# A change to a kernel

A Trainium2 kernel in Tile. Each change is traced through the code before it is run; then its result is given, and at the end why.

## The inputs

From the reference program:

~~~python
D_MODEL = 1024
BATCH = 1
SEQ = 1024
DEPTH = 1
D_MIX = D_MODEL
D_SGU = D_MIX // 2
SGU_GROUPS = 4
SGU_GROUP_DIM = D_SGU // SGU_GROUPS
CHUNK = 128
N_HEADS = 8
HEAD_DIM = (D_MIX - D_SGU) // N_HEADS
N_KV_HEADS = 2
GQA_GROUP = N_HEADS // N_KV_HEADS
ROT_DIM = HEAD_DIM // 4
ROPE_THETA = 500000.0
IDX_HEADS = 8
IDX_DIM = 64
TOPK_MAX = 256
Q_BLOCK = 128
D_FF = 4 * D_MODEL
EPS = 1e-6
COL_SIZES = (D_SGU, D_SGU,
             N_HEADS * HEAD_DIM,
             N_KV_HEADS * HEAD_DIM,
             N_KV_HEADS * HEAD_DIM,
             IDX_HEADS * IDX_DIM,
             IDX_DIM,
             IDX_HEADS)
D_IN = sum(COL_SIZES)
kernel_name = "hybrid_sgu_dsa_block"
_first_inputs = setup_inputs
_narrow_inputs = setup_inputs
~~~

The reference program's inputs, by name, type and shape:

~~~text
x: float32 [1, 1024, 1024]
c: float32 [1, 1024]
positions: int32 [1, 1024]
w_ada: float32 [1, 1024, 6144]
b_ada: float32 [1, 6144]
g_pre_mix: float32 [1, 1024]
w_in: float32 [1, 1024, 2376]
g_sgu_v: float32 [1, 512]
w_spatial: float32 [1, 4, 128, 128]
b_spatial: float32 [1, 4, 128]
g_out_sgu: float32 [1, 512]
g_out_attn: float32 [1, 512]
w_out: float32 [1, 1024, 1024]
g_post_mix: float32 [1, 1024]
g_pre_ffn: float32 [1, 1024]
w_ff1: float32 [1, 1024, 4096]
w_ff2: float32 [1, 4096, 1024]
g_post_ffn: float32 [1, 1024]
~~~

## The kernel

This version passes the check below. Parts that the changes do not touch are left out, as marked.

~~~python
import math
from contextlib import ExitStack
import concourse.bass as bass
import concourse.tile as tile
from concourse import mybir
from concourse._compat import with_exitstack
from concourse.masks import make_identity
F32 = mybir.dt.float32
F32R = mybir.dt.float32r
BF = mybir.dt.bfloat16
I32 = mybir.dt.int32
I16 = mybir.dt.int16
U16 = mybir.dt.uint16
AF = mybir.ActivationFunctionType
OP = mybir.AluOpType
PSUM = bass.MemoryType.PSUM
P = 128
S = 1024
D = 1024
NB = 8
KD = 8
DFF = 4096
EPS = 1e-6
TOPK = 256
NEG = -3.0e38
BIG = float(2.0 ** 100)
SGN = -2147483648
INV_FREQ = [float.fromhex(h) for h in (
    "0x1.0000000000000p+0", "0x1.8d275e0000000p-3", "0x1.3411900000000p-5", "0x1.ddee9c0000000p-8",
    "0x1.72ba440000000p-10", "0x1.1f91f00000000p-12", "0x1.be21880000000p-15", "0x1.5a0f4e0000000p-17")]
C_U, C_V, C_Q, C_K, C_VAL, C_QI, C_KI = 0, 512, 1024, 1536, 1664, 1792, 2304
@with_exitstack
def trunk(ctx, tc, x, c, positions, w_ada, b_ada, g_pre_mix, w_in, g_sgu_v, w_spatial, b_spatial,
          g_out_sgu, g_out_attn, w_out, g_post_mix, g_pre_ffn, w_ff1, w_ff2, g_post_ffn, out):
    nc = tc.nc
    V, A, G, T = nc.vector, nc.scalar, nc.gpsimd, nc.tensor
# ... lines 37 to 40 left out
    def nm(s):
        uid[0] += 1
        return f"{s}_{uid[0]}"
    def bcast_rows(src, n, parts=P):
        return bass.AP(tensor=src.tensor, offset=src.offset, ap=[[0, parts], [1, n]])
    def rows(src, r0, n):
        return bass.AP(tensor=src.tensor, offset=src.offset + r0 * P, ap=[[P, n], [1, P]])
    cst = ctx.enter_context(tc.tile_pool(name="cst", bufs=1))
    hm = ctx.enter_context(tc.tile_pool(name="hm", bufs=2))
    wp = ctx.enter_context(tc.tile_pool(name="wp", bufs=12))
    rp = ctx.enter_context(tc.tile_pool(name="rp", bufs=2))
    ps = ctx.enter_context(tc.tile_pool(name="ps", bufs=2, space=PSUM))
    def p_mm():
        return ps.tile([P, 512], F32, tag="mm", name=nm("mm"))
    def p_tr():
        return ps.tile([P, 512], F32, tag="tr", name=nm("tr"), bufs=3)
    def p_lg():
        return ps.tile([P, 512], F32, tag="lg", name=nm("lg"), bufs=3)
    def ct(shape, dt, name):
        return cst.tile(shape, dt, tag=name, name=name)
    def push(name, side="left"):
        st = ExitStack()
        return st, st.enter_context(tc.tile_pool(name=name, bufs=1, side=side, reuse_waits="tile"))
    def stage(n):
        tc.cur_priority = n * 100000
    def after(ins, prev):
        if prev is not None:
            tc.add_manual_dep(ins.ins, prev.ins.name,
                              mybir.DependencyInfo(mybir.DependencyClass.NoSync, mybir.DependencyReason.DATA),
                              reason="in this order")
# ... lines 71 to 77 left out
    def rstd_of(dst, ss, n):
        w = ss.shape[-1]
        V.tensor_scalar(dst, ss, 1.0 / n, EPS, op0=OP.mult, op1=OP.add)
        G.tensor_tensor(dst, dst, mhalf[:, :w], op=OP.pow)
    mid_stack, mid = push("mid")
    KS = mid.tile([P, 2, S], F32R, name="KS")
    VV = mid.tile([P, NB, 2, P], F32R, name="VV")
    boff = [P * (b * (b + 1) // 2) for b in range(NB)]
    soff = {b: boff[b] - boff[2] for b in range(2, NB)}
    o0_dram = nc.dram_tensor("o0_scratch", [S, 512], F32, kind="Internal").ap()
    ya_dram = nc.dram_tensor("ya_scratch", [S, 512], F32, kind="Internal").ap()
    b_stack, bp = push("bp", "right")
    BI = bp.tile([P, P * 36], BF, name="BI")
    k_stack, kp = push("kp", "right")
    KI = kp.tile([P, S], F32R, name="KI")
    t0_stack, t0 = push("t0")
    crow = t0.tile([8, P], F32, name="crow")
    nc.scalar.dma_start(crow, rows(c, 0, 8))
    NR = 92
    rtile = t0.tile([NR, P], F32, name="rtile")
    posr = t0.tile([8, P], I32, name="posr")
    XT = {}
    def load_x(j):
        XT[j] = wp.tile([P, D], F32, tag="w", name=nm("x"))
        nc.sync.dma_start(XT[j], x2d[j * P:(j + 1) * P, :])
    ADB = [hm.tile([P, KD, 2, 512], F32, tag="hm", name=nm("ada")) for _ in range(2)]
    def load_ada(h, ks):
        for k in ks:
            nc.sync.dma_start(ADB[h][:, k], w_ada[k * P:(k + 1) * P, :2048].rearrange(
                "p (g n) -> p g n", g=2)[:, :, h * 512:h * 512 + 512])
# ... lines 108 to 130 left out
    def ada_cols(dst, acc):
        p = p_mm()
        for e in range(8):
            T.matmul(p[:, e:e + 1], acc[:, e * P:(e + 1) * P], ones, start=True, stop=True)
        V.tensor_copy(dst, p[:, :8])
# ... lines 136 to 138 left out
    PEK = (0, 2)
    def ada_first(h):
        ks = slice(4 * h, 4 * h + 4)
        p = p_lg()
        acc = t0.tile([P, 1024], F32, tag="adacc", name=nm("adacc"), bufs=2)
        tile_of = [ADB[h][:, k].rearrange("p g n -> p (g n)") for k in range(KD)]
        np_ = PEK[h]
        for k in range(np_, KD):
            if k == np_:
                V.tensor_scalar(acc, tile_of[k], cact[:, k:k + 1], None, op0=OP.mult)
            else:
                V.scalar_tensor_tensor(acc, tile_of[k], cact[:, k:k + 1], acc, op0=OP.mult, op1=OP.add)
        src = [(tile_of[k], cact[:, k:k + 1]) for k in range(np_)] + [(acc, ones)]
        first = None
        for i, (t, r) in enumerate(src):
            for e in range(8):
                mm = T.matmul(p[:, e:e + 1], t[:, e * P:(e + 1) * P], r, start=i + e == 0,
                              stop=i == len(src) - 1 and e == 7)
                if first is not None:
                    after(mm, first)
                else:
                    first = mm
        m = mod1[:, :, ks]
# ... lines 162 to 165 left out
    def load_w(src, k0, parts, scale=None, nk=2, vec=False, tile_of=None):
        n = sum(q[2] for q in parts)
        r = rp.tile([P, nk, 512], F32, tag="raw", name=nm("raw"))
        for at, col, w in parts:
            nc.sync.dma_start(r[:, :, at:at + w],
                              src[k0 * P:(k0 + nk) * P, col:col + w].rearrange("(k p) n -> p k n", p=P))
        res = []
        for i in range(nk):
            t = tile_of(k0 + i) if tile_of else wp.tile([P, 2, 512], F32R, tag="w", name=nm("w"))
            split_w(t[:, 0, :n], t[:, 1, :n], r[:, i, :n], None if scale is None else scale[:, k0 + i:k0 + i + 1], vec)
            res.append(t)
        return res
    def split_w(hi, lo, r, scale, vec=False):
        if scale is None:
            if vec:
                V.tensor_copy(hi, r)
            else:
                A.activation(hi, r, AF.Copy)
            G.tensor_tensor(lo, r, hi.bitcast(F32), op=OP.subtract)
        else:
            A.activation(hi, r, AF.Copy, scale=scale)
            V.scalar_tensor_tensor(lo, r, scale, hi.bitcast(F32), op0=OP.mult, op1=OP.subtract)
    def w_chunk(src, parts, scale=None, vec=False, tile_of=None):
        res = []
        for k0 in range(0, KD, 2):
            res += load_w(src, k0, parts, scale, vec=vec, tile_of=tile_of)
        return res
    CS = ct([P, 2, 8, 16], F32, "CS")
    def rotary():
# ... lines 195 to 198 left out
        ang = t0.tile([P, 8, 8], F32, name="ang")
        for f in range(8):
            V.tensor_scalar(ang[:, :, f], pp[:, :8], INV_FREQ[f], None, op0=OP.mult)
        MAGIC = 1.5 * 2.0 ** 23
        c1, c2 = 6.28125, 2029.0 / 2.0 ** 20
        c3 = 2 * math.pi - c1 - c2
        for i, (turn, add) in enumerate(((0.25, math.pi / 2), (0.0, 0.0))):
            n_ = t0.tile([P, 64], F32, tag="rn", name=nm("n"), bufs=1)
# ... lines 207 to 210 left out
            r_ = t0.tile([P, 64], F32, tag="rr", name=nm("r"), bufs=1)
# ... lines 212 to 220 left out
    xT = [t0.tile([P, KD, 512], F32, tag="xT", name=nm("xT"), bufs=2) for _ in range(2)]
    hT = [hm.tile([P, 2, KD, 512], F32R, tag="hm", name=nm("hT")) for _ in range(2)]
    ssx = ct([P, 8], F32, "ssx")
    rsx = ct([P, 8], F32, "rsx")
    def pre_norm(j):
        xt = XT[j]
        jk = t0.tile([P, 1024], BF, tag="jk", name=nm("jk"), bufs=1)
# ... lines 228 to 230 left out
        for half in range(2):
# ... lines 232 to 236 left out
            if j < 4 or half == 0:
                A.activation(dst, p.rearrange("p (k t) -> p k t", k=4), AF.Copy)
            else:
                V.tensor_copy(dst, p.rearrange("p (k t) -> p k t", k=4))
    def modulate(hh, ks=range(KD), tok=slice(0, 512)):
        for k in ks:
            g, sh = G1[:, k:k + 1], SH1[:, k:k + 1]
            f = t0.tile([P, 512], F32, tag="hf", name=nm("hf"), bufs=2)[:, :tok.stop - tok.start]
            V.tensor_scalar(f, xT[hh][:, k, tok], g, sh, op0=OP.mult, op1=OP.add)
            hi = hT[hh][:, 0, k, tok]
            A.activation(hi, xT[hh][:, k, tok], AF.Identity, scale=g, bias=sh)
            (G if k % 4 in (1, 3) else V).tensor_tensor(hT[hh][:, 1, k, tok], f, hi.bitcast(F32), op=OP.subtract)
    def proj(p, j, wt, n, ks=range(KD)):
        h, t = hT[j // 4], (j % 4) * P
        first = None
        for k in ks:
            lh, ll = h[:, 0, k, t:t + P], h[:, 1, k, t:t + P]
            mm = T.matmul(p[:, :n], lh, wt[k][:, 0, :n], start=k == 0, stop=False)
            first = first or mm
            T.matmul(p[:, :n], lh, wt[k][:, 1, :n], start=False, stop=False)
            T.matmul(p[:, :n], ll, wt[k][:, 0, :n], start=False, stop=k == KD - 1)
        return first
    def rope(t, j, nh, pool):
        q = t.rearrange("p (h e) -> p h e", h=nh)[:, :, 0:16]
        a = pool.tile([P, 8, 16], F32, tag="ropea", name=nm("ra"), bufs=1)[:, :nh]
        b = pool.tile([P, 8, 16], F32, tag="ropeb", name=nm("rb"), bufs=1)[:, :nh]
        cb = CS[:, 0, j, None, :].to_broadcast([P, nh, 16])
        sb = CS[:, 1, j, None, :].to_broadcast([P, nh, 16])
        G.tensor_tensor(a, q, cb, op=OP.mult)
        G.tensor_tensor(b, q, sb, op=OP.mult)
        G.tensor_tensor(q[:, :, 0:8], a[:, :, 0:8], b[:, :, 8:16], op=OP.subtract)
        G.tensor_tensor(q[:, :, 8:16], a[:, :, 8:16], b[:, :, 0:8], op=OP.add)
    def dup_T(p, t, heads):
        for i, h in enumerate(heads):
            T.transpose(p[:, i * P:(i + 1) * P], t[:, h].rearrange("p w e -> p (w e)"), ident)
    WI = ct([P, NB, 8], F32, "WI")
# ... lines 273 to 285 left out
    modulate(0, range(4))
    p1 = [p_mm() if j < 2 else p_lg() for j in range(4)]
    for j in range(4):
        proj(p1[j], j, wC1, 328, range(4))
# ... lines 290 to 296 left out
    def keys_T(j, kv):
        pt = p_tr()
        dup_T(pt, kv, range(3))
        s = slice(j * P, (j + 1) * P)
        pt3 = pt[:, :384].rearrange("p (h t) -> p h t", h=3)
        A.activation(KS[:, :, s], pt3[:, 0:2], AF.Copy)
        A.activation(KI[:, s], pt3[:, 2], AF.Copy)
        V.tensor_tensor(KS[64:128, :, s], pt3[64:128, 0:2], KS[64:128, :, s].bitcast(F32), op=OP.subtract)
        V.tensor_tensor(KI[64:128, s], pt3[64:128, 2], KI[64:128, s].bitcast(F32), op=OP.subtract)
    for j in range(NB):
# ... lines 307 to 310 left out
        if j < 4:
            p = p1[j]
            proj(p, j, wC1, 328, range(4, KD))
        else:
            p = p_mm()
            proj(p, j, wC1, 328)
        kv = t0.tile([P, 3, 2, 64], F32, tag="kv", name=nm("kv"), bufs=3)
# ... lines 318 to 327 left out
    def q_stack(pool, q, grp, qs):
        qd = pool.tile([P, 4, 2, 64], F32, tag="qd", name=nm("qd"), bufs=1)
        qv = q[:, grp * 256:grp * 256 + 256].rearrange("p (h e) -> p h e", h=4)
        G.tensor_copy(qd, qv[:, :, None, :].to_broadcast([P, 4, 2, 64]))
        pt = p_tr()
        dup_T(pt, qd, range(4))
        A.activation(qs[:, 0], pt, AF.Copy)
        V.tensor_tensor(qs[:, 1], pt, qs[:, 0].bitcast(F32), op=OP.subtract)
        return qs
    def chunks(n):
        m = -(-n // 512)
        return [(i * (n // m), n // m) for i in range(m)]
    t0_stack.close()
    sc_stack, scp = push("scp")
    SC = scp.tile([P, P * 33], F32, name="SC")
    u_stack, up = push("up")
    gp_stack, gp = push("gp")
    gvb = gp.tile([P, 512], F32, name="gvb")
    nc.sync.dma_start(gvb, bcast_rows(g_sgu_v, 512))
    wsp = wp.tile([P, 4, P], F32, tag="w", name="wsp")
    nc.sync.dma_start(wsp, w_sp.rearrange("g t s -> t g s"))
    G.affine_select(out=wsp, in_=wsp, compare_op=OP.is_ge, fill=0.0, base=0, pattern=[[0, 4], [-1, P]],
                    channel_multiplier=1)
    WM = gp.tile([P, 4, P], F32, name="WM")
    pw = p_tr()
    for g in range(4):
        T.transpose(pw[:, g * P:(g + 1) * P], wsp[:, g, :], ident)
    A.activation(WM.rearrange("p a b -> p (a b)"), pw, AF.Copy)
    G.memset(BI[:, :boff[2]], 0.0)
    for b in range(2):
        e = boff[b + 1]
        G.affine_select(out=BI[:, e - P:e], in_=BI[:, e - P:e], compare_op=OP.is_ge, fill=-BIG, base=0,
                        pattern=[[-1, P]], channel_multiplier=1)
    i_stack, ip = push("ip", "right")
    stage(3)
    spare = up.tile([P, 1024], mybir.dt.int8, name="spare")
    wC0 = w_chunk(w_in, [(0, C_QI, 512)])
    QI = {}
    IB = (7, 6, 5, 4, 3, 2)
    def qi_proj(b):
        p = p_mm()
        proj(p, b, wC0, 512)
        QI[b] = ip.tile([P, 512], F32, tag="qi", name=nm("qi"), bufs=2)
        A.activation(QI[b], p, AF.Copy)
        rope(QI[b], b, 8, kp)
    def index(b):
        n = P * (b + 1)
        sc = SC[:, soff[b]:soff[b] + n]
        ch = chunks(n)
        for grp in range(2):
            qs = q_stack(ip, QI[b], grp, ip.tile([P, 2, 512], F32R, tag="qs", name=nm("qs"), bufs=2))
            for h4 in range(4):
                h = grp * 4 + h4
                r = ip.tile([P, 1024], F32, tag="relu", name=nm("relu"), bufs=2)
                for c0, w in ch:
                    pl = p_lg()
                    for q in range(2):
                        T.matmul(pl[:, :w], qs[:, q, h4 * P:(h4 + 1) * P], KI[:, c0:c0 + w], start=q == 0, stop=q == 1)
                    A.activation(r[:, c0:c0 + w], pl[:, :w], AF.Relu)
                if h == 0:
                    V.tensor_scalar(sc, r[:, :n], WI[:, b, h:h + 1], None, op0=OP.mult)
                else:
                    V.scalar_tensor_tensor(sc, r[:, :n], WI[:, b, h:h + 1], sc, op0=OP.mult, op1=OP.add)
        G.affine_select(out=sc[:, n - P:], in_=sc[:, n - P:], compare_op=OP.is_ge, fill=NEG, base=0,
                        pattern=[[-1, P]], channel_multiplier=1)
    for i, b in enumerate(IB):
        if i == 0:
            qi_proj(IB[0])
            qi_proj(IB[1])
            qi_proj(IB[2])
        elif i + 2 < len(IB):
            qi_proj(IB[i + 2])
        index(b)
    i_stack.close()
    k_stack.close()
    q_st, qp = push("qp", "right")
    p2_stack, p2 = push("p2", "right")
    mod2 = ct([P, 32], F32, "mod2")
    def ada_sum(g):
        acc = wp.tile([P, 1024], F32, tag="w", name=nm("adacc"))
        for k in range(KD):
            t = wp.tile([P, 1024], F32, tag="w", name=nm("ada"))
            nc.sync.dma_start(t, w_ada[k * P:(k + 1) * P, g * 1024:g * 1024 + 1024])
            if k == 0:
                V.tensor_scalar(acc, t, cact[:, 0:1], None, op0=OP.mult)
            else:
                V.scalar_tensor_tensor(acc, t, cact[:, k:k + 1], acc, op0=OP.mult, op1=OP.add)
        return acc
    G2 = ct([P, 8], F32, "G2")
    SH2 = ct([P, 8], F32, "SH2")
    gate = ct([P, 2, 8], F32, "gate")
    ADA = {}
    def ada_use(g):
        m = mod2[:, (g - 2) * 8:(g - 2) * 8 + 8]
        ada_cols(m, ADA[g])
        if g == 3:
            V.tensor_tensor(SH2, m, cols[:, 32:40], op=OP.add)
        elif g == 4:
            V.scalar_tensor_tensor(G2, m, 1.0, cols[:, 40:48], op0=OP.add, op1=OP.add)
            V.tensor_tensor(G2, G2, cols[:, 56:64], op=OP.mult)
        else:
            i, b0, g0 = (0, 24, 76) if g == 2 else (1, 48, 84)
            V.tensor_tensor(gate[:, i], m, cols[:, b0:b0 + 8], op=OP.add)
            V.tensor_tensor(gate[:, i], gate[:, i], cols[:, g0:g0 + 8], op=OP.mult)
    def gate_rows(dst, i):
        for hh in range(2):
            p = p_tr()
            for k in range(4):
                T.matmul(p[:, k * P:(k + 1) * P], gate[:, i, hh * 4 + k:hh * 4 + k + 1].to_broadcast([P, P]), ident,
                         start=True, stop=True)
            A.activation(dst[:, hh * 512:hh * 512 + 512], p, AF.Copy)
    stage(4)
    ssv = ct([P, NB, 4], F32, "ssv")
    ssa = ct([P, NB, 2], F32, "ssa")
    def gate_in(cc, j, p):
        uv = up.tile([P, 512], F32, tag="uv", name=nm("uv"), bufs=3)
        ge = A.activation(uv, p, AF.Gelu_apprx_tanh)
        vn = gp.tile([P, 2, P], F32, tag="vn", name=nm("vn"), bufs=2)
        ss = ssv[:, j, 2 * cc:2 * cc + 2]
        v = uv[:, 256:512]
        for i in range(2):
            A.activation(vn[:, i], v[:, i * P:(i + 1) * P], AF.Square, accum_out=ss[:, i:i + 1])
        G.tensor_tensor(v, v, gvb[:, 256 * cc:256 * cc + 256], op=OP.mult)
        G.tensor_scalar(ss, ss, 1.0 / P, EPS, op0=OP.mult, op1=OP.add)
        G.tensor_tensor(ss, ss, mhalf[:, :2], op=OP.pow)
        for i in range(2):
            A.activation(vn[:, i], v[:, i * P:(i + 1) * P], AF.Copy, scale=ss[:, i:i + 1])
        pend.append((cc, j, uv, vn))
        return ge
    def gate_out(cc, j, uv, vn):
        pg = p_tr()
        ya = gp.tile([P, 2, P], F32, tag="ya", name=nm("ya"), bufs=1)
        for i in range(2):
            T.matmul(pg[:, i * P:(i + 1) * P], WM[:, 2 * cc + i], vn[:, i], start=True, stop=True)
        for i in range(2):
            g = 2 * cc + i
            V.scalar_tensor_tensor(ya[:, i], pg[:, i * P:(i + 1) * P], cols[:, 72 + g:73 + g],
                                   uv[:, i * P:(i + 1) * P], op0=OP.add, op1=OP.mult)
        A.activation(pg[:, :2 * P], ya.rearrange("p a b -> p (a b)"), AF.Square, accum_out=ssa[:, j, cc:cc + 1])
        nc.sync.dma_start(ya_dram[j * P:(j + 1) * P, 256 * cc:256 * cc + 256], ya.rearrange("p a b -> p (a b)"))
    pend = []
    for cc in range(2):
        wt = w_chunk(w_in, [(0, C_U + 256 * cc, 256), (256, C_V + 256 * cc, 256)])
        for j in range(NB):
            p = p_mm()
            proj(p, j, wt, 512)
            if len(pend) > 1:
                gate_out(*pend.pop(0))
            last_gelu = gate_in(cc, j, p)
    wQ = w_chunk(w_in, [(0, C_Q, 512)])
    QT = {}
    OB = (0, 7, 1, 6, 5, 4, 3, 2)
    def q_proj(b, behind=None):
        p = p_mm()
        after(proj(p, b, wQ, 512), behind)
        QT[b] = qp.tile([P, 512], F32, tag="q", name=nm("q"), bufs=8)
        A.activation(QT[b], p, AF.Copy)
        rope(QT[b], b, 8, qp)
    for b in OB[:4]:
        q_proj(b)
        if pend:
            gate_out(*pend.pop(0))
    gp_stack.close()
    pe_stack, pe_pool = push("pe")
    pe = [pe_pool]
    stage(5)
    PRI = ((7, 400000), (6, 405000), (5, 415000), (4, 445000), (2, 445000), (3, 455000))
    nth = ct([P, 8], F32, "nth")
    for k in range(8):
        G.memset(nth[:, k:k + 1], float(k + 1))
    spare2 = up.tile([P, 7 * P], mybir.dt.int8, name="spare2")
    ON_ACT = (6, 4, 3)
    ST = {}
    KDS = ct([P, 6], F32, "kds")
    more = ct([P, 7], F32, "more")
    rest = ct([1, 1], I32, "rest")
    pick = ct([P, 8], F32, "pick")
    for b in range(2, NB):
        f, i = ct([P, 14], F32, f"self{b}"), ct([P, 3], I32, f"seli{b}")
        ST[b] = [f[:, k:k + 1] for k in range(6)] + [f[:, 6:14], KDS[:, b - 2:b - 1]] + [i[:, k:k + 1] for k in range(3)]
    def score(b):
        return SC[:, soff[b]:soff[b] + P * (b + 1)]
    def count(b, thr, dst):
        V.tensor_scalar(BI[:, boff[b]:boff[b] + P * (b + 1)], score(b), thr, None, op0=OP.is_ge, op1=OP.add, accum_out=dst)
    def search(u, top, tf, cnt, kd, kk, step=lambda: None):
        V.memset(tf, float(1 << top))
        for k in range(top, -1, -1):
            step()
            V.tensor_scalar(spare[:, :u.shape[-1]], u, tf, None, op0=OP.is_ge, op1=OP.add, accum_out=cnt)
            step()
            V.tensor_scalar(kk, cnt, kd, float(1 << k), op0=OP.is_ge, op1=OP.mult)
            step()
            V.scalar_tensor_tensor(tf, tf, -float(1 << (k - 1) if k else 1), kk, op0=OP.add, op1=OP.add)
    def search_signs(u, top, tf, cnt, kd, kk, kq):
        n = u.shape[-1]
        V.tensor_scalar(kq, kd, 2.0, -float(n), op0=OP.mult, op1=OP.add)
        V.memset(tf, 0.5 - float(1 << top))
        for k in range(top, -1, -1):
            A.activation(spare2[:, :n], u, AF.Sign, bias=tf, scale=1.0, accum_out=cnt)
            V.tensor_scalar(kk, cnt, kq, float(1 << k), op0=OP.is_ge, op1=OP.mult)
            V.scalar_tensor_tensor(tf, tf, float(1 << (k - 1) if k else 1), kk, op0=OP.add, op1=OP.subtract)
        V.tensor_scalar(tf, tf, -1.0, 0.5, op0=OP.mult, op1=OP.add)
    def select(b):
        n = P * (b + 1)
        cnt, sg, kk, tf, kq, lf, top8, kd, th, lo, hi = ST[b]
        sc = score(b)
        jb = BI[:, boff[b]:boff[b] + n]
        count(b, 0.0, cnt)
        V.tensor_scalar(sg, cnt, TOPK - 0.5, 2.0, op0=OP.is_ge, op1=OP.mult)
        V.tensor_scalar(sg, sg, 1.0, None, op0=OP.subtract)
        a = (2 * TOPK - 1 - n) / 2.0
        V.tensor_scalar(kd, sg, a, n - TOPK + 1 + a, op0=OP.mult, op1=OP.add)
        V.tensor_scalar(jb, sc.bitcast(BF).rearrange("p (n two) -> p n two", two=2)[:, :, 1], sg, None, op0=OP.mult)
        u = jb.bitcast(I16)
        if b in ON_ACT:
            search_signs(u, 14, tf, cnt, kd, kk, kq)
        else:
            search(u, 14, tf, cnt, kd, kk)
        V.tensor_copy(hi, tf)
        V.tensor_scalar(spare[:, :n], u, tf, None, op0=OP.is_gt, op1=OP.add, accum_out=cnt)
        V.tensor_tensor(kd, kd, cnt, op=OP.subtract)
        V.scalar_tensor_tensor(jb.bitcast(U16), u, tf, sc.bitcast(U16).rearrange("p (n two) -> p n two", two=2)[:, :, 0],
                               op0=OP.is_equal, op1=OP.mult)
        v = jb.bitcast(U16)
        V.max(out=top8, in_=v)
        V.tensor_scalar(pick, nth, kd, None, op0=OP.is_equal)
        V.tensor_tensor_reduce(pick, pick, top8, scale=1.0, scalar=0.0, op0=OP.mult, op1=OP.add, accum_out=lf)
    def search_rest():
        V.tensor_scalar(more[:, :6], KDS, 8.0, None, op0=OP.is_gt, op1=OP.add, accum_out=more[:, 6:7])
        p = p_tr()
        flag = T.matmul(p[:1, :1], more[:, 6:7], ones, start=True, stop=True)
        V.tensor_copy(rest, p[:1, :1])
        with tc.tile_critical():
            r = V.value_load(rest)
            with V.If(r > 0):
                for b in range(2, NB):
                    cnt, sg, kk, tf, kq, lf, top8, kd, th, lo, hi = ST[b]
                    search(BI[:, boff[b]:boff[b] + P * (b + 1)].bitcast(U16), 15, lf, cnt, kd, kk, V.drain)
                V.drain()
        for b in OB[4:]:
            q_proj(b, flag)
    masked, lowest = [None], [None]
    def mask(b):
        n = P * (b + 1)
        cnt, sg, kk, tf, kq, lf, top8, kd, th, lo, hi = ST[b]
        sc = score(b)
        first = V.tensor_copy(lo, lf)
        if b < 7:
            after(first, lowest[0])
        V.scalar_tensor_tensor(th, hi, 16, lo, op0=OP.logical_shift_left, op1=OP.bitwise_or)
        V.tensor_tensor(tf, th.bitcast(F32), sg, op=OP.mult)
        lt = BI[:, boff[b]:boff[b] + n]
        eq = up.tile([P, 1024], BF, tag="uv", name=nm("eq"), bufs=3)[:, :n]
        after(first, masked[0])
        V.tensor_scalar(lt, sc, tf, None, op0=OP.is_lt, op1=OP.add, accum_out=cnt)
        V.tensor_scalar(eq, sc, tf, BIG, op0=OP.is_equal, op1=OP.mult)
        V.tensor_tensor_scan(sc, eq, eq, 0.0, op0=OP.add, op1=OP.max)
        V.tensor_scalar(cnt, cnt, float(TOPK - n), BIG, op0=OP.add, op1=OP.mult)
        V.tensor_tensor(cnt, cnt, sc[:, n - 1:n], op=OP.add)
        V.scalar_tensor_tensor(eq, sc, cnt, eq, op0=OP.is_gt, op1=OP.mult)
        masked[0] = V.scalar_tensor_tensor(lt, lt, -BIG, eq, op0=OP.mult, op1=OP.subtract)
    for b, pri in PRI:
        tc.cur_priority = pri
        select(b)
    stage(6)
    gout = cols[:, 64:72]
    sso = ct([P, NB, 2], F32, "sso")
    mT = {}
    rsa = ct([P, NB], F32, "rsa")
    ssb = ct([P, NB], F32, "ssb")
    rsb = ct([P, NB], F32, "rsb")
    mxs = ct([P, NB, 8], F32, "mxs")
    sms = ct([P, NB, 8], F32, "sms")
    def merge_T(j, half, src):
        h, t = j // 4, (j % 4) * P
        if h not in mT:
            mT[h] = hm.tile([P, 2, KD, 512], F32R, tag="hm", name=nm("mT"))
        p = p_tr()
        for i in range(4):
            T.transpose(p[:, i * P:(i + 1) * P], src[:, i * P:(i + 1) * P], ident)
        p4 = p.rearrange("p (k t) -> p k t", k=4)
        hi = mT[h][:, 0, half * 4:half * 4 + 4, t:t + P]
        A.activation(hi, p4, AF.Copy)
        V.tensor_tensor(mT[h][:, 1, half * 4:half * 4 + 4, t:t + P], p4, hi.bitcast(F32), op=OP.subtract)
    units = [(b, grp, pair) for b in OB for grp in range(2) for pair in range(2)]
    QS, LT, YB, PO, FM = {}, {}, {}, {}, {}
    def logits(u):
        b, grp, pair = units[u]
        ch = chunks(P * (b + 1))
        bias = BI[:, boff[b]:boff[b] + P * (b + 1)]
        for h2 in range(2):
            h4 = pair * 2 + h2
            h = grp * 4 + h4
            L = wp.tile([P, 1024], F32, tag="w", name=nm("L"))[:, :P * (b + 1)]
            top = 3e38
            for i, (c0, cw) in enumerate(ch):
                pl = p_lg()[:, :cw]
                for q in range(2):
                    T.matmul(pl, QS[b, grp][:, q, h4 * P:(h4 + 1) * P], KS[:, grp, c0:c0 + cw], start=q == 0, stop=q == 1)
                m = (mxs if i == len(ch) - 1 else sms)[:, b, h:h + 1]
                lowest[0] = V.tensor_tensor_reduce(L[:, c0:c0 + cw], pl, bias[:, c0:c0 + cw], scale=-0.125, scalar=top,
                                       op0=OP.add, op1=OP.min, accum_out=m)
                top = m
            ex = A.activation(L, L, AF.Exp, scale=-1.0, bias=top, accum_out=sms[:, b, h:h + 1])
            after(ex, last_gelu)
            LT[u, h2] = L
    def values(u):
        b, grp, pair = units[u]
        ns = b + 1
        if pair == 0:
            PO[b, grp] = p_mm()
        po = PO[b, grp][:, pair * 256:pair * 256 + 256]
        for s0 in range(0, ns, 2):
            cnt_s = min(2, ns - s0)
            pt = probs_T(u, s0, cnt_s)
            wd = cnt_s * 256
            e = pe[0].tile([P, 2, 512], F32R, tag="pT", name=nm("pT"), bufs=2)
            hi, lo = e[:, 0, :wd], e[:, 1, :wd]
            if on_pool(u, s0):
                r = rp.tile([P, 2, 512], F32, tag="raw", name=nm("pr"))[:, 0, :wd]
                A.activation(r, pt[:, :wd], AF.Copy)
                A.activation(hi, pt[:, :wd], AF.Copy)
                G.tensor_tensor(lo, r, hi.bitcast(F32), op=OP.subtract)
            else:
                A.activation(hi, pt[:, :wd], AF.Copy)
                V.tensor_tensor(lo, pt[:, :wd], hi.bitcast(F32), op=OP.subtract)
            for si in range(cnt_s):
                for q in range(2):
                    first = pair == 0 and s0 + si + q == 0
                    mm = T.matmul(po, VV[:, s0 + si, grp], e[:, q, si * 256:si * 256 + 256], start=first,
                                  stop=pair == 1 and s0 + si == ns - 1 and q == 1)
                    if first:
                        FM[b, grp] = mm
                    else:
                        after(mm, FM[b, grp])
    def on_pool(u, s0):
        b = units[u][0]
        if b < 2:
            return False
        return (s0 // 2) % 2 == 0 if b > 5 else s0 == 0 if b == 5 else u % 4 < 2
    def values_T(b, grp):
        oT = p2.tile([P, 512], F32, tag="yb", name=nm("oT"), bufs=3)
        A.activation(oT, PO[b, grp], AF.Copy)
        p = p_tr()
        for i in range(4):
            T.transpose(p[:, i * P:(i + 1) * P], oT[:, i * P:(i + 1) * P], ident)
        normed(yb_of(b)[:, grp * 256:grp * 256 + 256].rearrange("p (h e) -> p h e", h=4),
               p.rearrange("p (h w e) -> p h e w", h=4, w=2), b, grp * 4, 4)
    def probs_T(u, s0, cnt_s):
        pt = p_tr()
        for si in range(cnt_s):
            for h2 in range(2):
                T.transpose(pt[:, (si * 2 + h2) * P:(si * 2 + h2 + 1) * P],
                            LT[u, h2][:, (s0 + si) * P:(s0 + si + 1) * P], ident)
        return pt
    def yb_of(b):
        if b not in YB:
            YB[b] = p2.tile([P, 512], F32, tag="yb", name=nm("yb"), bufs=3)
        return YB[b]
    def normed(dst, src, b, h, n):
        V.reciprocal(sms[:, b, h:h + n], sms[:, b, h:h + n])
        V.tensor_reduce(dst, src, op=OP.add, axis=mybir.AxisListType.X)
        V.tensor_tensor(dst, dst, sms[:, b, h:h + n, None].to_broadcast([P, n, 64]), op=OP.mult)
    def finish(b):
        yb = YB[b]
        jb = p2.tile([P, 512], BF, tag="jb", name=nm("jb"), bufs=1)
        A.activation(jb, yb, AF.Square, accum_out=ssb[:, b:b + 1])
        rstd_of(rsb[:, b:b + 1], ssb[:, b:b + 1], 512)
        V.tensor_scalar(yb, yb, rsb[:, b:b + 1], None, op0=OP.mult)
        merge_T(b, 1, yb)
    def finish_a(b):
        ya = p2.tile([P, 512], F32, tag="yb", name=nm("ya"), bufs=3)
        nc.sync.dma_start(ya, ya_dram[b * P:(b + 1) * P, :])
        V.tensor_tensor(rsa[:, b:b + 1], ssa[:, b, 0:1], ssa[:, b, 1:2], op=OP.add)
        rstd_of(rsa[:, b:b + 1], rsa[:, b:b + 1], 512)
        V.tensor_scalar(ya, ya, rsa[:, b:b + 1], None, op0=OP.mult)
        merge_T(b, 0, ya)
    def stack_for(u):
        if u < len(units) and units[u][2] == 0:
            b, grp, _ = units[u]
            QS[b, grp] = q_stack(p2, QT[b], grp, wp.tile([P, 2, 512], F32R, tag="w", name=nm("qs")))
    def oproj(p, j, wt):
        h, t = mT[j // 4], (j % 4) * P
        for k in range(KD):
            lh, ll = h[:, 0, k, t:t + P], h[:, 1, k, t:t + P]
            T.matmul(p, lh, wt[k][:, 0], start=k == 0, stop=False)
            T.matmul(p, lh, wt[k][:, 1], start=False, stop=False)
            T.matmul(p, ll, wt[k][:, 0], start=False, stop=k == KD - 1)
    def oproj0(j):
        p = p_mm()
        oproj(p, j, WO[0])
        o0 = p2.tile([P, 512], F32, tag="yb", name=nm("o0"), bufs=3)
        A.activation(o0, p, AF.Copy)
        jk = p2.tile([P, 512], BF, tag="jb", name=nm("jk"), bufs=1)
        A.activation(jk, o0, AF.Square, accum_out=sso[:, j, 0:1])
        nc.sync.dma_start(o0_dram[j * P:(j + 1) * P, :], o0)
    WO = {}
    def wo_tile(k):
        if k < 6:
            return op_.tile([P, 2, 512], F32R, tag="wo", name=nm("wo"), bufs=6)
        return wp.tile([P, 2, 512], F32R, tag="w", name=nm("wo"))
    MASKS = {4: 6, 6: 5, 8: 4, 9: 3, 10: 2}
    stack_for(0)
    logits(0)
    stack_for(2)
    for u, (b, grp, pair) in enumerate(units):
        if u == 3:
            at = tc.cur_priority
            tc.cur_priority = 465000
            search_rest()
            mask(7)
            tc.cur_priority = at
        if u + 1 < len(units):
            logits(u + 1)
        if u and u % 2 == 0:
            values_T(*units[u - 1][:2])
        values(u)
        if u in MASKS:
            mask(MASKS[u])
        if u == 12:
            pe_stack.close()
            u_stack.close()
            sc_stack.close()
            o_stack, op_ = push("op")
            pe[0] = op_
        stack_for(u + 3)
        if u % 4 == 2:
            finish_a(b)
        if u in (24, 28):
            ada_use(u // 4 - 4)
        if u in (20, 24, 28):
            ADA[u // 4 - 3] = ada_sum(u // 4 - 3)
        if u % 4 == 1 and u > 1:
            finish(OB[u // 4 - 1])
        if u == 14:
            WO[0] = w_chunk(w_out, [(0, 0, 512)], gout, tile_of=wo_tile)
        if u >= 19 and u % 2:
            oproj0(OB[(u - 19) // 2])
    values_T(OB[-1], 1)
    finish(OB[-1])
    oproj0(OB[-1])
    ada_use(4)
    o_stack.close()
    p2_stack.close()
    q_st.close()
    b_stack.close()
    mid_stack.close()
    stage(8)
    late = ctx.enter_context(tc.tile_pool(name="late", bufs=1, side="left", reuse_waits="tile"))
    g2b = late.tile([P, D], F32, name="g2b")
    fa_stack, fa = push("fa", "right")
    TT2 = fa.tile([P, 2, 4, 512], F32R, name="TT2")
    TT3 = fa.tile([P, 2, 4, 512], F32R, name="TT3")
    fc_stack, fc = push("fc")
    l2_stack, l2 = push("l2")
    g1b = l2.tile([P, D], F32, name="g1b")
    gate_rows(g1b, 0)
    def split(hi, lo, src, eng):
        A.activation(hi, src, AF.Copy)
        eng.tensor_tensor(lo, src, hi.bitcast(F32), op=OP.subtract)
    rso = ct([P, NB], F32, "rso")
    ss2 = ct([P, NB], F32, "ss2")
    rs2 = ct([P, NB], F32, "rs2")
    HB = {}
    def h2_block(j, y):
        t = (j % 4) * P
        hh = j // 4
        if hh not in HB:
            HB[hh] = hm.tile([P, 2, KD, 512], F32R, tag="hm", name=nm("hb"))
        f = y.rearrange("p (k t) -> p k t", k=KD)
        for half in range(2):
            ks = slice(half * 4, half * 4 + 4)
            p = p_tr()
            for i in range(4):
                k = half * 4 + i
                T.transpose(p[:, i * P:(i + 1) * P], y[:, k * P:(k + 1) * P], ident)
            for i in range(4):
                k = half * 4 + i
                g, sh = G2[:, k:k + 1], SH2[:, k:k + 1]
                if half == 0:
                    A.activation(f[:, k, :], p[:, i * P:(i + 1) * P], AF.Identity, scale=g, bias=sh)
                else:
                    V.tensor_scalar(f[:, k, :], p[:, i * P:(i + 1) * P], g, sh, op0=OP.mult, op1=OP.add)
        tk = slice(t, t + P)
        if hh == 0:
            for half in range(2):
                ks = slice(half * 4, half * 4 + 4)
                split(HB[0][:, 0, ks, tk], HB[0][:, 1, ks, tk], f[:, ks], V)
            return
        b11 = [HB[0][:, q, 0:4, tk].bitcast(F32) for q in range(2)]
        t1 = l2.tile([P, 4, P], F32, tag="t1", name=nm("t1"), bufs=1)
        V.tensor_tensor(t1, f[:, 0:4], b11[0], op=OP.subtract)
        V.tensor_tensor(t1, t1, b11[1], op=OP.subtract)
        split(HB[1][:, 0, 0:4, tk], HB[1][:, 1, 0:4, tk], t1, V)
        split(HB[1][:, 0, 4:8, tk], HB[1][:, 1, 4:8, tk], f[:, 4:8], V)
        G.tensor_tensor(f[:, 0:4], f[:, 4:8], f[:, 0:4], op=OP.subtract)
        split(TT3[:, 0, :, tk], TT3[:, 1, :, tk], f[:, 0:4], V)
        G.tensor_tensor(f[:, 4:8], f[:, 4:8], t1, op=OP.subtract)
        split(TT2[:, 0, :, tk], TT2[:, 1, :, tk], f[:, 4:8], V)
    wo = w_chunk(w_out, [(0, 512, 512)], gout)
    for j in range(NB):
        xt = l2.tile([P, D], F32, tag="x", name=nm("x"), bufs=4)
        nc.sync.dma_start(xt, x2d[j * P:(j + 1) * P, :])
        o0 = l2.tile([P, 512], F32, tag="o0", name=nm("o0"), bufs=2)
        nc.sync.dma_start(o0, o0_dram[j * P:(j + 1) * P, :])
        p = p_mm()
        oproj(p, j, wo)
        x1 = l2.tile([P, D], F32, tag="x1", name=nm("x1"), bufs=2)
        A.activation(x1[:, 0:512], p, AF.Square, accum_out=sso[:, j, 1:2])
        V.tensor_tensor(rso[:, j:j + 1], sso[:, j, 0:1], sso[:, j, 1:2], op=OP.add)
        rstd_of(rso[:, j:j + 1], rso[:, j:j + 1], D)
        V.scalar_tensor_tensor(x1[:, 0:512], o0, rso[:, j:j + 1], g1b[:, 0:512], op0=OP.mult, op1=OP.mult)
        V.scalar_tensor_tensor(x1[:, 512:], p, rso[:, j:j + 1], g1b[:, 512:], op0=OP.mult, op1=OP.mult)
        V.tensor_tensor(x1, x1, xt, op=OP.add)
        nc.sync.dma_start(out2d[j * P:(j + 1) * P, :], x1)
        A.activation(xt, x1, AF.Square, accum_out=ss2[:, j:j + 1])
        rstd_of(rs2[:, j:j + 1], ss2[:, j:j + 1], D)
        A.activation(xt, x1, AF.Copy, scale=rs2[:, j:j + 1])
        h2_block(j, xt)
    l2_stack.close()
    stage(9)
    fd_stack, fd = push("fd")
    TT4 = fd.tile([P, 2, 4, 512], F32R, name="TT4")
    NP = DFF // (2 * P)
    x_dram = {i: nc.dram_tensor(f"x_scratch{i}", [P, NP, 512], F32, kind="Internal").ap() for i in range(1, 8)}
    BANK = (p_lg, p_tr, p_mm, p_lg, p_tr, p_mm, p_lg, p_tr)
    nbank = [0]
    def bank():
        nbank[0] += 1
        return BANK[(nbank[0] - 1) % 8]()
    B11, B21 = (HB[0][:, :, i * 4:i * 4 + 4] for i in range(2))
    T1, B22 = (HB[1][:, :, i * 4:i * 4 + 4] for i in range(2))
    def ctile():
        return fc.tile([P, 512], F32, tag="c", name=nm("c"), bufs=4)
    def wtile():
        return wp.tile([P, 2, 4, P], F32R, tag="w", name=nm("w"))
    def load_w1(pi):
        r = []
        for kh in range(2):
            t = rp.tile([P, 4, 2 * P], F32, tag="raw", name=nm("raw"))
            nc.sync.dma_start(t, w1[kh * 512:(kh + 1) * 512, pi * 2 * P:(pi + 1) * 2 * P].rearrange(
                "(k p) n -> p k n", p=P))
            r.append(t)
        return {(fi, kh): r[kh][:, :, fi * P:(fi + 1) * P] for fi in range(2) for kh in range(2)}
    def wsplit(src, eng):
        t = wtile()
        split(t[:, 0], t[:, 1], src, eng)
        return t
    def product(p, a, b, start=True, stop=True, more=False):
        ms = []
        for k in range(4):
            ms.append(T.matmul(p, a[:, 0, k], b[:, 0, k], start=start and k == 0, stop=False, skip_group_check=more))
            ms.append(T.matmul(p, a[:, 0, k], b[:, 1, k], start=False, stop=False, skip_group_check=more))
            ms.append(T.matmul(p, a[:, 1, k], b[:, 0, k], start=False, stop=stop and k == 3, skip_group_check=more))
        return ms[0], ms[-1]
    def store_x(i, pi, f):
        nc.sync.dma_start(x_dram[i][:, pi], f)
    def dtile():
        return fd.tile([P, 512], F32, tag="d", name=nm("d"), bufs=7)
    def store_sums(pi, a00, a01, a10, a11):
        x5, x6, x3 = dtile(), dtile(), dtile()
        V.tensor_tensor(x5, a10, a11, op=OP.add)
        store_x(5, pi, x5)
        V.tensor_tensor(x6, x5, a00, op=OP.subtract)
        store_x(6, pi, x6)
        V.tensor_tensor(a10, a00, a10, op=OP.subtract)
        store_x(7, pi, a10)
        V.tensor_tensor(x3, a01, x6, op=OP.subtract)
        store_x(3, pi, x3)
    def relu2(f, src):
        V.scalar_tensor_tensor(f, src, 0.0, src, op0=OP.max, op1=OP.mult)
    NF = 2
    part, AW, F0 = {}, {}, {}
    for pi in range(NF):
        raw = load_w1(pi)
        AW[pi] = {key: wsplit(raw[key], G) for key in raw}
        for fi in range(2):
            p = bank()
            product(p, AW[pi][fi, 0], B11)
            part[pi, fi] = ctile()
            A.activation(part[pi, fi], p, AF.Copy)
            p = bank()
            product(p, AW[pi][fi, 1], B21)
            f = F0[pi, fi] = dtile()
# ... lines 912 to 925 left out
    for k in range(4):
        t = fd.tile([P, 512], F32, tag="s", name=nm("t4"), bufs=4)
# ... lines 928 to 931 left out
    def stile():
        return fd.tile([P, 4, P], F32, tag="s", name=nm("s"), bufs=4)
    def wparts(pi):
        raw = load_w1(pi)
        a11, a12, a21, a22 = raw[0, 0], raw[0, 1], raw[1, 0], raw[1, 1]
        w = {1: wsplit(a11, V)}
        s1 = stile()
# ... lines 939 to 952 left out
    BP = {1: B11, 5: T1, 6: TT2, 7: TT3, 4: TT4, 2: B21, 3: B22}
    pe_last = [None]
    def chained(p, w, i, start):
        first, last = product(p, w[i], BP[i], start=start, more=not start)
        after(first, pe_last[0])
        pe_last[0] = last
    def relu_sq(f, src):
        A.activation(f, src, AF.Relu)
        A.activation(f, f, AF.Square)
    def ends(pi, w, X, Y, u2, f11, f22):
        f21, f12 = dtile(), dtile()
        chained(X, w, 4, False)
        relu_sq(f21, X)
        store_x(2, pi, f21)
        chained(Y, w, 3, False)
        V.tensor_tensor(f12, u2, Y, op=OP.add)
        relu_sq(f12, f12)
        store_sums(pi, f11, f21, f12, f22)
    open_ = None
    for pi in range(NF, NP):
# ... lines 973 to 978 left out
        X, Y, Z = bank(), bank(), bank()
# ... lines 980 to 1003 left out
    fb0 = ctx.enter_context(tc.tile_pool(name="fb0", bufs=1, side="right", reuse_waits="tile"))
    fb = ctx.enter_context(tc.tile_pool(name="fb", bufs=1, side="right", reuse_waits="tile"))
    CC = hm.tile([P, 4, 4, 512], F32, tag="hm", name=nm("cc"))
    XX = hm.tile([P, 16, 512], F32, tag="hm", name=nm("xx"))
    GP = 8
# ... lines 1009 to 1013 left out
    ORDER = ((1, 0, True, C11), (2, 1, True, C11), (6, 0, False, C12), (5, 1, True, C22), (7, 0, False, C22),
             (3, 1, False, C12), (4, 0, False, C21))
    SETS = ((p_lg, p_tr, p_mm, p_lg), (p_tr, p_mm, p_lg, p_tr))
    seen = set()
    def load_b(pi, fi):
        t = (fb if fi else fb0).tile([P, 2, 512], F32, tag="b", name=nm("b"), bufs=GP)
        ft = 2 * pi + fi
        nc.sync.dma_start(t, w2[ft * P:(ft + 1) * P, :].rearrange("p (t n) -> p t n", t=2))
        return t
    def load_x(i, pi):
        t = rp.tile([P, 2, 512], F32, tag="raw", name=nm("rx"))
        nc.sync.dma_start(t, x_dram[i][:, pi:pi + 2])
        return t
    def fsplit(src):
        t = wp.tile([P, 2, 512], F32R, tag="w", name=nm("w"))
        split(t[:, 0], t[:, 1], src, V)
        return t
    def mms(p, t, x, y, start, stop, more):
        ms = []
        for n, (qa, qb) in enumerate(((0, 0), (0, 1), (1, 0))):
            ms.append(T.matmul(p, x[:, qa, t * P:(t + 1) * P], y[:, qb], start=start and n == 0, stop=stop and n == 2,
                               skip_group_check=more))
        after(ms[0], pe_last[0])
        pe_last[0] = ms[-1]
    def evacuate(q, t, p):
        c = CC[:, q, t]
        if (q, t) in seen:
            V.tensor_tensor(c, c, p, op=OP.add)
        else:
            seen.add((q, t))
            A.activation(c, p, AF.Copy)
    def quarter_done(q, t):
        j, dh, c = (q // 2) * 4 + t, q % 2, CC[:, q, t]
        jk = fb.tile([P, 512], BF, tag="jk", name=nm("jk"), bufs=2)
        A.activation(jk, c, AF.Square, accum_out=sq[:, j, dh:dh + 1])
        V.tensor_tensor(c, c, g2b[:, dh * 512:dh * 512 + 512], op=OP.mult)
    FIRST_HALF = (0, 1)
    OUT_ROWS = {}
    def half_row(j):
        i = FIRST_HALF[j // 4]
        V.tensor_scalar(rsf[:, j:j + 1], sq[:, j, i:i + 1], 1.0 / D, EPS, op0=OP.mult, op1=OP.add)
    def row_in(j):
        OUT_ROWS[j] = x1s[:, j % 4]
        nc.sync.dma_start(OUT_ROWS[j], out2d[j * P:(j + 1) * P, :])
    def row_done(j):
        i = 1 - FIRST_HALF[j // 4]
        r = rsf[:, j:j + 1]
        V.tensor_scalar(r, sq[:, j, i:i + 1], 1.0 / D, r, op0=OP.mult, op1=OP.add)
        G.tensor_tensor(r, r, mhalf[:, :1], op=OP.pow)
        for dh in range(2):
            a, xh = CC[:, (j // 4) * 2 + dh, j % 4], OUT_ROWS[j][:, dh * 512:dh * 512 + 512]
            V.scalar_tensor_tensor(a, a, r, xh, op0=OP.mult, op1=OP.add)
            nc.sync.dma_start(out2d[j * P:(j + 1) * P, dh * 512:dh * 512 + 512], a)
    NG = NP // GP
    for g in range(NG):
# ... lines 1069 to 1072 left out
        for i, half, fresh, q in ORDER:
# ... lines 1074 to 1076 left out
            ops = []
            tail = GP // 2 if last and i == 4 else 0
            for n, pi in enumerate(prs):
                if i == 1:
# ... lines 1081 to 1091 left out
                elif i == 4:
                    V.tensor_tensor(b1[n][:, 0], b1[n][:, 0], y6[n], op=OP.subtract)
                yr = (y6[n] if i == 6 else b0[n][:, int(i == 5)] if i in (1, 5, 7) else b1[n][:, int(i == 3)])
                ops.append((fsplit(rx[:, n % 2]), fsplit(yr)))
                if n < GP - tail:
# ... lines 1097 to 1107 left out
            for t in range(4):
                if i in (2, 7, 3, 4):
                    quarter_done(q, t)
                if i in (2, 7):
                    half_row(t if i == 2 else 4 + t)
                elif i in (3, 4):
                    row_done(t if i == 3 else 4 + t)
                if i == 3:
                    row_in(4 + t)
_INS = ["x", "c", "positions", "w_ada", "b_ada", "g_pre_mix", "w_in", "g_sgu_v", "w_spatial", "b_spatial",
        "g_out_sgu", "g_out_attn", "w_out", "g_post_mix", "g_pre_ffn", "w_ff1", "w_ff2", "g_post_ffn"]
_OUTS = [((1, 1024, 1024), "float32")]
def kernel(**inputs):
# ... lines 1121 to 1127 left out
    for name in _INS:
        a = _np.ascontiguousarray(inputs[name])
        arrays[f"in_{name}_dram"] = a
        args.append(nc.dram_tensor(f"in_{name}_dram", a.shape, _mybir.dt.from_np(a.dtype), kind="ExternalInput").ap())
    for i, (shape, dtype) in enumerate(_OUTS):
        dt = _mybir.dt.from_np(_np.dtype(dtype))
        args.append(nc.dram_tensor(f"out_{i}_dram", shape, dt, kind="ExternalOutput").ap())
# ... lines 1135 to 1139 left out
~~~

## The check

Each version is built for the chip and then run in the instruction-level simulator with its race detector on. The run must end, and the outputs must be finite and agree with the reference within bounds. A version can fail by a data race, a semaphore race, a deadlock, NaN or inf, wrong values, a read of memory that it has not written, or a refusal by the build. The simulator fills memory that was never written with NaN and refuses most reads of bytes that still belong to an earlier tile. Tile gives a tile its slot at its first write; tiles of one tag take their slots in the order in which the code first writes them, while other ready work may be reordered; a deadlock over slots is found when the kernel is built.

## Change 1, to the kernel above

~~~diff
--- before.py
+++ after.py
@@ -489,7 +489,7 @@
             gate_out(*pend.pop(0))
     gp_stack.close()
     pe_stack, pe_pool = push("pe")
-    pe = [pe_pool]
+    pe = [pe_pool, 2]
     stage(5)
     PRI = ((7, 400000), (6, 405000), (5, 415000), (4, 445000), (2, 445000), (3, 455000))
     nth = ct([P, 8], F32, "nth")
@@ -641,10 +641,10 @@
             cnt_s = min(2, ns - s0)
             pt = probs_T(u, s0, cnt_s)
             wd = cnt_s * 256
-            e = pe[0].tile([P, 2, 512], F32R, tag="pT", name=nm("pT"), bufs=2)
+            e = pe[0].tile([P, 2, 512], F32R, tag="pT", name=nm("pT"), bufs=pe[1])
             hi, lo = e[:, 0, :wd], e[:, 1, :wd]
             if on_pool(u, s0):
-                r = rp.tile([P, 2, 512], F32, tag="raw", name=nm("pr"))[:, 0, :wd]
+                r = p2.tile([P, 512], F32, tag="pr", name=nm("pr"), bufs=1)[:, :wd]
                 A.activation(r, pt[:, :wd], AF.Copy)
                 A.activation(hi, pt[:, :wd], AF.Copy)
                 G.tensor_tensor(lo, r, hi.bitcast(F32), op=OP.subtract)
@@ -666,7 +666,7 @@
             return False
         return (s0 // 2) % 2 == 0 if b > 5 else s0 == 0 if b == 5 else u % 4 < 2
     def values_T(b, grp):
-        oT = p2.tile([P, 512], F32, tag="yb", name=nm("oT"), bufs=3)
+        oT = p2.tile([P, 512], F32, tag="oT", name=nm("oT"), bufs=1)
         A.activation(oT, PO[b, grp], AF.Copy)
         p = p_tr()
         for i in range(4):
@@ -749,7 +749,7 @@
             u_stack.close()
             sc_stack.close()
             o_stack, op_ = push("op")
-            pe[0] = op_
+            pe[:] = op_, 3
         stack_for(u + 3)
         if u % 4 == 2:
             finish_a(b)
~~~

### Trace

1. The diff, hunk by hunk.
 - `pe = [pe_pool, 2]` adds a buffer count beside the pool.
 - `values` takes `pT` with `bufs=pe[1]`. Its Pool-path copy `r` moves from `rp` tag `raw` to `p2` tag `pr`, [P,512] F32, one slot.
 - `values_T` moves `oT` from tag `yb` (three slots) to tag `oT`, one slot, in `p2`.
 - At u == 12, `pe[:] = op_, 3` changes the pool and gives `pT` three slots in `op`.

2. Does the list mutation reach the readers? `pe[:] = op_, 3` replaces both elements in place, so `pe[0]` and `pe[1]` stay a pair. For u = 0..12, `values(u)` runs before the switch and asks `pe_pool` for 2. From u = 13 it asks `op_` for 3. No pool sees two counts for `pT`.

3. Is `pr` legal and fully written? For u = 4 (b = 7), s0 = 0 takes the Pool path with wd = 512. `A.activation(r, pt[:, :wd], AF.Copy)` writes all of `r`, then `G.tensor_tensor(lo, r, hi.bitcast(F32)...)` reads SBUF operands only, so GpSimd never touches PSUM. For odd ns the final wd is 256, and `[:, :wd]` has the same extent for writer and reader. Every byte read has a writer.

4. Can one `pr` slot deadlock? The next `r` waits for the previous subtraction. That needs only `r` and `hi`, where `hi` is written from the same `pt`; none of these needs a later `pr`. For b = 7 the Pool path occurs at s0 = 0 and 4, in order. The wait chain ends each time.

5. Can one `oT` slot deadlock? At u = 2, `values_T` writes `oT` from `PO`, and four transposes read it into `p`; the slot is then free. The next first write is at u = 4. The transposes need a `tr` bank but no later `oT`. Tag `yb` keeps `yb`, `ya` and `o0` in code order and loses one user, which only loosens it. Ordering of reuse is Tile's tracking, so no unordered access appears.

6. Do three `pT` slots alter the accumulation? The matmuls still use `start=first`, and the others follow `FM[b, grp]` through `after`. The PSUM output and its group are unchanged.

7. Does the space hold? Common pools per partition: `hm` 2 × 32768 = 65536, `wp` 12 × 4096 = 49152, `rp` 2 × 4096 = 8192, giving 122880. Add `mid` 16384, `BI` 9216, and `qp` 8 × 2048 + 2048 + 1024 = 19456. Running total 167936 without `cst`.
 Old `p2` is `yb` 6144 + `qd` 2048 + `jb` 1024 = 9216. New `p2` adds `pr` 2048 and `oT` 2048: 13312.

8. Before u = 12, the left side adds `SC` 16896, `up` 1024 + 6144 + 896 = 8064, and `pe` 8192, together 33152. Old total: 167936 + 9216 + 33152 = 210304. New: 214400. After u = 12, `op` is `wo` 6 × 4096 = 24576 plus `pT`: 8192 before, 12288 now. Old: 167936 + 9216 + 32768 = 209920. New: 167936 + 13312 + 36864 = 218112. All exclude `cst`.

9. What is the limit? The Trainium skill's SBUF page gives about 208 KiB usable, 212992 bytes. Printed `cst` tiles add roughly 3 to 4 KiB (`CS` 1024, `WI` 256, `mxs` and `sms` 512, the `self` tiles 336, and others). The passing version therefore already comes to slightly more than that figure, so the actual bound must be somewhat higher than the approximate one. `kernel` has lines left out where the bound could be set.

10. How much higher? Other phases without `cst`: the index phase is 122880 + 16384 + 9216 + 5120 + 16896 + 8064 + 7168 + 22528 = 208256, and the first feed-forward phase is about 202 KiB. The peaks cluster, and `op` was 384 bytes smaller than the region it replaces. The new peak is 7808 bytes above the old one. It exceeds the documented figure by 5120 bytes before any constant.

11. Weighing: the data path, slots and PSUM groups close in steps 2 to 6. The one open fault is space, 218112 bytes plus constants after u = 12, which would be met first, in the build. The forecast is a refusal for lack of SBUF, uncertain because the exact bound is not printed.

Verdict before the run: the build refuses it (chance of passing: 42 in 100).

### Result

The version was refused by the build.

~~~text
ValueError: Not enough space for pool "p2" with 13 kb per partition, max_allocated=0 in MemoryType.SB. There was 10.03125 kb per partition left
  Pool allocated at kernel.py:63
  line 1136, in kernel: trunk(tc, *args)
~~~

## Trying a fix

Steps 7 and 8 found it: their 13312 bytes are the message's 13 kb, against 10.03125 kb left (10272 bytes). The old 9216 fitted. Step 8's later growth of `op`, 4096 bytes, lies behind this refusal, so `p2` and `op` both need offsets.

~~~diff
--- before.py
+++ after.py
@@ -481,5 +481,5 @@
         p = p_mm()
         after(proj(p, b, wQ, 512), behind)
-        QT[b] = qp.tile([P, 512], F32, tag="q", name=nm("q"), bufs=8)
+        QT[b] = qp.tile([P, 512], F32, tag="q", name=nm("q"), bufs=7)
         A.activation(QT[b], p, AF.Copy)
         rope(QT[b], b, 8, qp)
@@ -683,5 +683,5 @@
     def yb_of(b):
         if b not in YB:
-            YB[b] = p2.tile([P, 512], F32, tag="yb", name=nm("yb"), bufs=3)
+            YB[b] = p2.tile([P, 512], F32, tag="yb", name=nm("yb"), bufs=2)
         return YB[b]
     def normed(dst, src, b, h, n):
@@ -697,5 +697,5 @@
         merge_T(b, 1, yb)
     def finish_a(b):
-        ya = p2.tile([P, 512], F32, tag="yb", name=nm("ya"), bufs=3)
+        ya = p2.tile([P, 512], F32, tag="yb", name=nm("ya"), bufs=2)
         nc.sync.dma_start(ya, ya_dram[b * P:(b + 1) * P, :])
         V.tensor_tensor(rsa[:, b:b + 1], ssa[:, b, 0:1], ssa[:, b, 1:2], op=OP.add)
@@ -717,5 +717,5 @@
         p = p_mm()
         oproj(p, j, WO[0])
-        o0 = p2.tile([P, 512], F32, tag="yb", name=nm("o0"), bufs=3)
+        o0 = p2.tile([P, 512], F32, tag="yb", name=nm("o0"), bufs=2)
         A.activation(o0, p, AF.Copy)
         jk = p2.tile([P, 512], BF, tag="jb", name=nm("jk"), bufs=1)
@@ -724,6 +724,6 @@
     WO = {}
     def wo_tile(k):
-        if k < 6:
-            return op_.tile([P, 2, 512], F32R, tag="wo", name=nm("wo"), bufs=6)
+        if k < 5:
+            return op_.tile([P, 2, 512], F32R, tag="wo", name=nm("wo"), bufs=5)
         return wp.tile([P, 2, 512], F32R, tag="w", name=nm("wo"))
     MASKS = {4: 6, 6: 5, 8: 4, 9: 3, 10: 2}
~~~

`p2` becomes 11264 bytes and `qp` 17408, their old sum; `op` returns to 32768. `QT[0]` is dead before the eighth `q` tile. Without `oT`, tag `yb` holds at most two live tiles in code order. Three `WO` tiles leave nine `w` slots, where attention's count peaks at seven. The remaining risk is a deadlock over the fewer `yb` or `w` slots, judged small. Chance of passing: 86 in 100.

The patched version passed the check.

The run confirms that the patched pools fit and finish without deadlock in the simulator; the patched version was not run on a chip. No run tried the `op` trim alone. The forecast's "`qp` 17408, their old sum" is wrong: `qp` falls from 17408 to 15360, and its sum with `p2` stays 26624. The patch cures the fault for the check. It gives up one `q` slot, one `yb` slot, and one `w` slot to `WO`. Keeping `pT` at two slots would also trim `op`, but drop part of the change.

## Why change 1 failed

A pool must fit in the space left beside the pools already placed; the rule comes from the message. Before the change, `r` borrowed a `raw` slot of `rp` and `oT` a `yb` slot, so neither added bytes to `p2`, and the pool fitted with 1056 bytes to spare. The two new tags add 4096 at once, 3040 too many. Nothing in the message concerns `op`, and which left-side pools were counted is not printed.

On a chip. The build refuses this version, so no program exists and nothing reaches a chip.

The trace in hindsight. The deciding part is the size of `p2` in step 7, which holds.

Step 7's "8 × 2048 + 2048 + 1024 = 19456" is false: `qp` holds `q`, `ropea` and `ropeb`, 17408; `qd` is in `p2`. The base is 165888, and each old and new total in step 8 drops by 2048.

Step 9's "already comes to slightly more than that figure" is false: 208256 plus its own 3 to 4 KiB stays below 212992, so the "somewhat higher" bound inferred from it is unsupported.

Step 10's "by 5120 bytes" is 3072.

Step 11 repeats 218112, which is 216064, and places the fault "after u = 12"; the message names `p2`, which opens before that. Before the switch, 212352 plus `CS` alone, 1024, already passes 212992.

The result settles the doubt about fit; the exact bound stays unprinted.

To carry over. When a change gives tiles their own tags in a pool, add that pool's tags up in bytes and compare with the space left beside every pool open with it. Assign each helper's tiles to the pool it is actually passed.
